# A change to a kernel

A Trainium2 kernel in raw Bass. Each change is traced through the code before it is run; then its result is given, and at the end why.

## The inputs

From the reference program:

~~~python
D_MODEL = 1024
BATCH = 1
SEQ = 512
DEPTH = 1
GRID_W = 64
CTX_LEN = 256
N_HEADS_NA = 8
HEAD_DIM_NA = 64
WIN_H = 8
WIN_W = 16
NA_QCOLS = 16
NA_KCOLS = 32
N_HEADS_MLA = 8
MLA_Q_RANK = 768
MLA_KV_RANK = 256
MLA_NOPE_DIM = 64
MLA_ROPE_DIM = 32
MLA_V_DIM = 64
D_FF = 2816
ROPE_BASE = 10000.0
RMS_EPS = 1e-6
ATTN_QBLOCK = 128
N_MOD = 9
HALF_STEP = 0.5
NA_WIDTH = N_HEADS_NA * HEAD_DIM_NA
MLA_QK_DIM = MLA_NOPE_DIM + MLA_ROPE_DIM
IN_SPLITS = (NA_WIDTH, 2 * NA_WIDTH, 3 * NA_WIDTH, 3 * NA_WIDTH + MLA_Q_RANK,
             3 * NA_WIDTH + MLA_Q_RANK + MLA_KV_RANK,
             3 * NA_WIDTH + MLA_Q_RANK + MLA_KV_RANK + MLA_ROPE_DIM)
IN_COLS = IN_SPLITS[-1] + 2 * D_MODEL
PLE_DIM = 256
ML_HEADS = 4
ML_DQK = 128
ML_DV = 256
ML_CONV = 4
ML_CHUNK = 64
SW_Q_HEADS = 16
SW_KV_HEADS = 4
SW_HEAD_DIM = 64
SW_WINDOW = 128
D_FF_2 = 4 * D_MODEL
EPS = 1e-6
ML_QK_W = ML_HEADS * ML_DQK
ML_V_W = ML_HEADS * ML_DV
SW_Q_W = SW_Q_HEADS * SW_HEAD_DIM
def setup_inputs(seed=0):
    out = dict(first_inputs(seed))
    for name, value in second_inputs(seed + 1).items():
        if name != "x":
            out[name + "_2"] = value
    return out
def setup_inputs(seed=0):
    import zlib
    import numpy as np
    out = dict(_drawn_inputs(seed))
    spreads = {}
    factors = {'norm_g': 4.601,
     'b_gate': 3.954,
     'g_q_lora': 8.0,
     'g_kv_lora': 8.0,
     'rpb': 8.0,
     'mlstm_norm_g_2': 4.099,
     'sinks_2': 36.306,
     'norm_ple_g_2': 35.088}
    for name, (base, spread) in spreads.items():
        noise = np.random.default_rng([zlib.crc32(name.encode()), seed]).standard_normal(out[name].shape)
        drawn = base * np.exp(spread * noise) if base else spread * noise
        out[name] = jnp.asarray(drawn.astype(out[name].dtype))
    for name, factor in factors.items():
        out[name] = (out[name] * factor).astype(out[name].dtype)
    return out
~~~

## The kernel

This version passes the check below. Parts that the changes do not touch are left out, as marked.

~~~python
from contextlib import ExitStack
import numpy as np
import concourse.bass as bass
from concourse import mybir
F32 = mybir.dt.float32
ALU = mybir.AluOpType
ACT = mybir.ActivationFunctionType
AX = mybir.AxisListType
P = 128
D = 1024
KC = D // P
S = 512
# ... lines 13 to 21 left out
ML_Q_RANK, ML_KV_RANK, NOPE, ROPE, V_D = 768, 256, 64, 32, 64
# ... lines 23 to 30 left out
RING = 4
UNIT = 16 * P
# ... lines 33 to 70 left out
HALF = S // 2
THIRDS = T // 2
PHASE = 8
# ... lines 74 to 110 left out
V_DOWN2 = [_downs(DOWN2, 0, 4, True)]
V_UP2.update(_ups(UP2, 16, FF))
V_DOWN2 += [_downs(DOWN2, 1, 4, False), _downs(DOWN2, 2, 3, False)]
# ... lines 114 to 118 left out
V_UP3 = _ups(UP3, 1, 8)
V_DOWN3 = [_downs(DOWN3, 0, 4, False)]
V_UP3.update(_ups(UP3, 8, 12))
V_DOWN3.append(_downs(DOWN3, 1, 4, False))
# ... lines 123 to 128 stand in the diff
TOTALS_2 = [TOTALS_1[-1] + 6 + 4 * n for n in (0, 4, 8, 11)]
TOTALS_M = [TOTALS_2[-1] + 4 * n for n in (1, 2, 3)]
# ... lines 131 to 136 stand in the diff
    places, r = {}, 2
    for v in range(V_FFN1):
        n = 2 if v in V_UP1.values() or v in V_DOWN1[0] else 0 if v in V_DOWN1[3] else 1
        places[v] = range(r, r + n)
        r += n
    return places, r
def copied_upto(v):
    return sum(1 for u in range(v + 1) if FAST[u][2])
ROWS_OF, N_ROWS = _row_places()
def _places(columns):
    at, out = 0, {}
# ... lines 148 to 157 left out
BOTH = [(0, S, 0), (S, T, 1)]
CONTEXT = [(S, T, 1)]
HALVES = [(0, S // 2, 0), (S // 2, S, 0)]
# ... lines 161 to 163 left out
SCALE1, SCALE2, SCALE3, GATE1, GATE2, GATE3 = range(6)
# ... lines 165 to 167 left out
def build(nc, xT, cB, w_ada, params, consts, weights, rpb, pT, out):
    with ExitStack() as ctx:
# ... lines 170 to 175 left out
        bank = ctx.enter_context(nc.psum_tensor("banks", [P, 8, 512], F32))
        x_t = sb("residual", KC * T)
        h_t = sb("normed", KC * T)
        big = sb("big", 20736)
# ... lines 180 to 194 left out
        X = view(x_t, 0, KC, T)
        H = view(h_t, 0, KC, T)
# ... lines 197 to 209 left out
        def con(name, i, n, rows=P):
            return cst[0:rows, CONST[name] + i:CONST[name] + i + n]
        ident, ones = con("ident", 0, P), con("ones", 0, P)
# ... lines 213 to 241 left out
        HR = [view(big, 0, PHASE, S), view(big, 4096, PHASE, S)]
# ... lines 243 to 249 left out
        def row_sum(buffer, rows, i, p, n=1):
# ... lines 251 to 271 left out
            if buffer == 2 and i == 0:
                t, at = (bias_t, 10 * HALF) if p < 2 else (bm_t, 0)
            elif buffer == 1 and i == 3:
# ... lines 275 to 278 left out
                return t[:, at + p % 2 * HALF:at + (p % 2 + n) * HALF].rearrange("p (k t) -> p k t", k=n)
            block = (HT + [TH])[buffer][:, i - 1, :]
            return block[:, p * HALF:(p + n) * HALF].rearrange("p (k t) -> p k t", k=n)
        Y1, Y2 = H[:, :, S:S + HALF], X[:, :, S:S + HALF]
        SQA, SQB = sq_t[:, 0:2 * S], tmp_t[:, 0:2 * S]
# ... lines 284 to 289 stand in the diff
                else:
                    t, at = (big, 19328 + i * kp * P) if i < 2 else (bm_t, 0) if i == 2 else (cst, 2 * P + 4 * THIRDS)
            elif v < V_LATER:
                t, at = big, 15616 + v % 2 * UNIT + i * kp * P
            elif v < V_FFN2 and (v - V_LATER) % 2 == 0:
                t, at = (big, 19712) if i < 2 else (p_sb, 0)
                at += i % 2 * kp * P
            elif v < V_FFN2:
                t, at = big, 13312 + i * kp * P
            elif V_BEFORE2 <= v < V_FFN3:
                t, at = big, 4096 + v % 2 * UNIT + i * kp * P
            else:
                t, at = big, 16384 + v % 2 * UNIT + i * kp * P
            return t[:, at:at + kp * P]
        def tmps(v):
            s = v % 2
            if v < V_FFN1:
                t = (sq_t, tmp_t)[s]
                return [t[:, i * THIRDS:(i + 1) * THIRDS] for i in range(4)] + [rs[:, s * THIRDS:(s + 1) * THIRDS]]
            if v < V_LATER:
                return [sq_t[:, (3 * s + i) * HALF:(3 * s + i + 1) * HALF] for i in range(3)] + [None, None]
            if v < V_FFN2:
                return MERGE1_TMPS[3 * s:3 * s + 3] + [None, None]
            if V_BEFORE2 <= v < V_FFN3:
                return MERGE2_TMPS[3 * s:3 * s + 3] + [None, None]
            return [bias_t[:, (5 * s + i) * HALF:(5 * s + i + 1) * HALF] for i in range(5)]
# ... lines 316 to 328 left out
        unit_begun = sem("unit_begun")
# ... lines 330 to 333 left out
        dve_c, act_c = sem("dve_chain"), sem("act_chain")
        def stages(count, name, *signals):
            shared = {s: sem(f"{name}_{s}") for s in signals}
            return [dict(shared, base=i * KC, turn=i) for i in range(count)]
# ... lines 338 to 350 left out
        late = st("norm_late", "xnew", "sq", "sq_used", "root", "ready", "y_root")
        nmix = [dict(late, base=i * KC, turn=i, scaled_before=i * KC) for i in range(2)]
# ... lines 353 to 357 left out
        ana = st("att_na", "s", "bias", "max", "exp", "inverse", "norm", "t", "tc", "pv", "oc")
        amla = st("att_mla", "s", "max", "exp", "norm", "t", "tc", "pv", "oc")
        asw = st("att_sw", "s", "biased", "max", "norm", "t", "tc", "pv", "oc")
        lora = st("lora", "sq", "sq_used", "root", "normed")
        gen = st("mla_gen", "kr", "kr_roped", "q", "qc", "rot4", "rot", "q_roped", "k", "kc", "v", "vc")
        mrg1, mrg2 = stages(2, "merge", "gate", "free")
        ple = st("ple", "done", "gate", "free")
        conv = st("conv", "raw", "mixed", "ready")
        prj2 = st("proj2", "done", "act", "dve")
        gate = st("gates", "pre", "exp", "lf", "soft", "rows", "cols", "ready")
        ml = st("mlstm", "bcast", "minus_m", "diag", "e", "s", "w", "used", "acc", "num", "sq", "ssq", "total", "root", "head")
        og = st("ogate", "done", "act", "gate", "free")
        sums, sums_c, prod = sem("weight_sums"), sem("weight_sums_chain"), sem("fast_products")
# ... lines 371 to 383 stand in the diff
            at = 5 * FIRST2 * HALF + f * S
            return bias_t[:, at:at + S]
        OUT1_BANK = ((6, 7), (3 * (1 - FIRST2), 3 * (1 - FIRST2) + 1))
        OUT1_SUM, NB_SUM = 3 * FIRST2 + 2, 3 * (1 - FIRST2) + 2
# ... lines 388 to 393 left out
        def grid_cols(rows, first):
            return rows.rearrange("p (r w) -> p r w", w=GRID_W)[:, :, first:first + K_COLS]
# ... lines 396 to 422 left out
        def slot(n, at=0, k=UNIT):
            base = (n % RING) * UNIT + at
            return ring[:, base:base + k]
        def zones(v):
            return [bank[:, 3 * (v % 2) + i, 0:half_of(v)] for i in range(3)]
# ... lines 428 to 431 left out
        def _(sp):
            def claim(n, i=0):
                if n + (0 if isinstance(i, int) else RING) >= RING:
                    sp.wait_ge(unit_begun, i * RING + (n - RING + 2))
            def load(n, unit, i, floats):
# ... lines 437 to 439 left out
                sp.dma_start(slot(n, 0, floats), src[:, 0:floats]).then_inc(landed[n % RING], 16)
# ... lines 441 to 447 left out
            for name, part, first_unit, count, floats in STREAM:
# ... lines 449 to 454 left out
                if count // RING >= 2:
                    whole = count // RING
                    first = 1 if n < RING else 0
# ... lines 458 to 473 left out
        def _(pe):
            def begin(n, i=0):
                pe.wait_ge(landed[n % RING], i * 16 + 16 * (n // RING + 1))
# ... lines 477 to 481 left out
            def sum_squares(g, k, parts, banks, count=KC):
                pe.wait_ge(g["sq"], g["base"] + k + 1)
                for (a, b, _), n in zip(parts, banks):
                    last = nc.tensor.matmul(bank[:, n, 0:b - a], ones, SQ[:, k % 2, a:b],
                                            start=(k == 0), stop=(k == count - 1))
                return last
            def turn_over(count, rows, at=7, width=S):
                for _ in range(count):
                    nc.tensor.matmul(bank[:, at, 0:width], rows[:, 0:P], rows[:, 0:width], start=True, stop=True)
            def norm_sums(g, parts, banks=(6, 5), between=None):
                for k in range(KC):
                    sum_squares(g, k, parts, banks).then_inc(g["sq_used"], 1)
                    if between is not None and k < KC - 1:
                        turn_over(1, between, 7, P)
            def sums_between(g, parts, k):
                for j in SQUARES_AFTER.get(k, ()):
                    sum_squares(g, j, parts, (5,)).then_inc(g["sq_used"], 1)
            def out_halves(name, g, rhs, banks, free, before, merged, between):
                first = SEQ[name]
# ... lines 501 to 518 left out
            def fast(v, rows, buffer, totals=None, freed=None, lead=None, late=None):
                n, kp = unit_of(v)
                za, zb, zc = zones(v)
                w = [weight_sum(v, i, kp) for i in range(4)]
                def raw(m, j):
                    if v in V_VM:
                        return lambda p: slot(n, (2 * p + j) * 256 + m * P, P)
                    return lambda p: slot(n, (m * 2 * kp + 2 * p + j) * P, P)
                def total(i):
                    return lambda p: w[i][:, p * P:(p + 1) * P]
                def rows_raw(j, l):
                    return lambda p: rows[:, 2 * p + j, l * half_of(v):(l + 1) * half_of(v)]
                def rows_total(i):
                    return lambda p: row_sum(buffer, rows, i, p)[:, 0, :]
                def product(z, stationary, moving, opens, begins=False):
                    if v in V_VM:
                        for q in range(2):
                            for p in range(kp):
                                last = nc.tensor.matmul(z[:, q * P:(q + 1) * P], moving(p)[:, q * P:(q + 1) * P],
                                                        stationary(p), start=opens and p == 0 and q == 0,
                                                        stop=p == kp - 1, skip_group_check=True)
                                if begins and p == 0 and q == 0:
                                    last.then_inc(unit_begun, 1)
                        return last.then_inc(prod, 1)
                    for p in range(kp):
                        last = nc.tensor.matmul(z, stationary(p), moving(p),
                                                start=opens and p == 0, stop=p == kp - 1, skip_group_check=True)
                        if begins and p == 0:
                            last.then_inc(unit_begun, 1)
                    return last.then_inc(prod, 1)
                begin(n)
                if v >= 2:
                    pe.wait_ge(c11, copied_upto(v - 2))
                    pe.wait_ge(took, 5 * (v - 1))
                if freed is not None:
                    pe.wait_ge(hid, freed)
# ... lines 555 to 557 left out
                pe.wait_ge(sums, v + 1)
                if totals is not None:
                    pe.wait_ge(hts, totals)
                product(zb, total(1), rows_total(1), True)
                if late is not None:
                    late()
                product(zc, total(0), rows_total(0), True)
                pe.wait_ge(took, 5 * v + 1)
                product(zb, total(2), rows_total(2), False)
                pe.wait_ge(snap, v + 1)
                product(za, raw(0, 1), rows_raw(1, 0), False)
                pe.wait_ge(took, 5 * v + 2)
# ... lines 570 to 575 stand in the diff
                    fast(units["branch", order[0], o], rows_first, buffer, totals[1])
                    fast(units["gate", order[1], o], H, 3)
                    fast(units["branch", order[1], o], rows_second, buffer + 1, totals[2])
            def first_up(n, s, passes):
                begin(n)
                for i, (ready, before, (a, b, _)) in enumerate(passes):
                    for k in range(KC):
                        pe.wait_ge(ready, before + k + 1)
                        for w in range(2):
                            last = mm(bank[:, 3 * s + w, a:b], slot(n, (w * KC + k) * P, P), H[:, k, a:b], k == 0,
# ... lines 586 to 590 left out
            def fast_down(vs, i, hidden, totals):
                pe.wait_ge(hid, hidden)
                for v in vs:
                    fast(v, HR[i % 2], i % 2, totals)
            def squares_total(g):
                pe.wait_ge(g["added"], 2 * g["turn"] + 2)
                nc.tensor.matmul(bank[:, 6, :], ones, SQA[:, 0:S], start=True, stop=False)
                nc.tensor.matmul(bank[:, 6, :], ones, SQA[:, S:2 * S], start=False, stop=False)
                pe.wait_ge(g["done"], 4 * g["turn"] + 4)
                nc.tensor.matmul(bank[:, 6, :], ones, SQB[:, 0:S], start=False, stop=False)
                nc.tensor.matmul(bank[:, 6, :], ones, SQB[:, S:2 * S], start=False, stop=True).then_inc(g["used"], 1)
            def squares_of_both(g):
                def total(rows, part, at, first):
                    a, b, _ = BOTH[part]
                    for k in range(2):
                        last = nc.tensor.matmul(bank[:, at, 0:b - a], ones, rows[:, k * T + a:k * T + b],
                                                start=first and k == 0, stop=not first and k == 1)
                    return last
                pe.wait_ge(g["added"], 2 * g["turn"] + 2)
# ... lines 610 to 612 left out
                pe.wait_ge(g["done"], 4 * g["turn"] + 4)
                total(SQB1, 0, 6, False).then_inc(g["used"], 1)
                total(SQB1, 1, 7, False).then_inc(g["used"], 1)
            def added_sums(g, parts, banks, added):
# ... lines 617 to 619 left out
                pe.wait_ge(g["sq"], g["base"] + KC)
# ... lines 621 to 623 left out
            still = con("cos", 0, S)
            def transposed(at, rows):
                return nc.tensor.transpose(at, rows, ident)
            def attention(g, units, scores, pieces, turn, values, s_freed, t_banks, o_banks, per_out, together,
                          between=None):
# ... lines 629 to 632 left out
                for i in range(units + 3):
# ... lines 634 to 639 left out
                    if 2 <= i < units + 2:
                        u = i - 2
                        pe.wait_ge(g["norm"], u + 1)
# ... lines 643 to 656 left out
            def first_three(g, n, ready):
                def part(units, c, ks):
                    a, b, _ = BOTH[c]
                    for k in ks:
                        if units[0] == 0:
                            pe.wait_ge(ready, c * KC + k + 1)
                        for f in units:
                            for w in range(2):
                                at = first_bank(f, c, w)
                                ins = nc.tensor.matmul(bank[:, at[0], at[1]:at[1] + b - a],
                                                       slot(n + f, (w * KC + k) * P, P), H[:, k, a:b],
                                                       start=k == 0 and (c == 0 or w == 0), stop=k == KC - 1,
                                                       skip_group_check=True)
# ... lines 670 to 774 left out
            nc.tensor.matmul(bank[:, 5, 0:CTX], ones, SQ[:, 0, S:T], start=True, stop=True).then_inc(lora["sq_used"], 1)
# ... lines 776 to 870 left out
            for t in range(NA_HEADS // 2):
                if t >= 2:
                    pe.wait_ge(gen["kc"], t - 1)
                for k in range(KVR):
                    for at, a, b in ((2 * (t % 2), 0, S), (2 * (t % 2) + 1, S, T)):
                        for e in range(2):
                            last = mm(bank[64 * e:64 * e + NOPE, at, 0:b - a],
                                      slot(n, ((2 * t + e) * KVR + k) * NOPE, NOPE), CKV[:, k, a:b], k == 0, k == KVR - 1)
                            if (t, k, a, e) == (0, 0, 0, 0):
                                last.then_inc(unit_begun, 2)
# ... lines 881 to 914 left out
            def beside_out1(o):
                if o == 0:
                    pe.wait_ge(out1["sq_used"], KC - 1)
                    pe.wait_ge(out1["sq"], KC)
# ... lines 919 to 925 left out
            for i, (x, y, _) in enumerate(HALVES):
                for k in range(KC):
# ... lines 928 to 938 left out
                    if i == 0:
                        for j in SQUARES_LATER.get(k, ()):
                            pe.wait_ge(nb["sq"], KC + j + 1)
                            nc.tensor.matmul(bank[:, NB_SUM, 0:HALF], ones, NB_SQ[:, j, :], start=(j == 0),
                                             stop=(j == KC - 1)).then_inc(nb["sq_used"], 1)
            fast_up([V_UP2[f] for f in range(2, 16)], 1, TOTALS_2[0])
# ... lines 945 to 955 stand in the diff
            for i, (x, y, _) in enumerate(HALVES):
                for k in range(KC):
                    pe.wait_ge(nmix[i]["ready"], nmix[i]["scaled_before"] + k + 1)
                    for b in range(4):
                        last = mm(bank[:, b, x:y], slot(n + b // 2, (b % 2 * KC + k) * P, P), H[:, k, x:y], k == 0,
# ... lines 961 to 968 stand in the diff
                    begin(n)
                for k in range(KC):
                    last = mm(bank[:, b, :], slot(n, (b % 2 * KC + k) * P, P), H[:, k, 0:S], k == 0, k == KC - 1,
                              b % 2 == 0 and k == 0)
                last.then_inc(conv["raw"], 1)
            for b in PROJ2:
                n = SEQ["k_sw"] + b // 2
                if b % 2 == 0:
                    begin(n)
# ... lines 978 to 1004 left out
            pe.wait_ge(c11, copied_upto(V_QSW[3]))
            pe.wait_ge(took, 5 * (V_QSW[3] + 1))
# ... lines 1007 to 1175 left out
        def _(act):
# ... lines 1177 to 1183 left out
            def norm_squares(g, parts):
                (a, b, _), = parts
                for k in range(KC):
                    act.wait_ge(g["xnew"], g["base"] + k + 1)
                    if k >= 2:
                        act.wait_ge(g["sq_used"], g["base"] + k - 1)
                    A(SQ[:, k % 2, a:b], X[:, k, a:b], ACT.Square).then_inc(g["sq"], 1)
# ... lines 1191 to 1203 left out
            def halves_root(n, signal):
                inverse_roots(HALVES, [(n, a) for a, _, _ in HALVES], signal, D)
            def norm(g, parts, shift, banks=(6, 5)):
                act.wait_ge(g["sq_used"], g["base"] + KC)
                root(g, parts, banks, g["root"], D)
                if shift is not None:
                    for k in range(KC):
                        for c, (a, b, col) in enumerate(parts):
                            act.wait_ge(g["scaled"], g["base"] + len(parts) * k + c + 1)
                            A(H[:, k, a:b], H[:, k, a:b], ACT.Identity,
                              bias=MODS[:, shift * KC + k, col:col + 1]).then_inc(g["ready"], 1)
            def post_norm(g, prev, parts):
                act.wait_ge(prev["sq_used"], prev["base"] + KC)
                root(g, parts, (4, 5), g["y_root"], D)
                norm_squares(g, parts)
# ... lines 1219 to 1232 left out
            def half_root(n, i, signal):
                inverse_roots(HALVES[i:i + 1], [(n, HALVES[i][0])], signal, D)
            def nb_squares(i, ks):
                x, y, _ = HALVES[i]
# ... lines 1237 to 1245 left out
            def fast_snap(v):
                s1 = tmps(v)[0]
# ... lines 1248 to 1259 left out
            def up2_units(vs):
                for v in vs:
                    u2, g1 = tmps(v)[1], tmps(v)[4]
# ... lines 1263 to 1277 left out
            def last_down(v0, rows, g):
                for m in range(4):
                    fast_snap(v0 + m)
                    if m >= 1:
                        squares(v0, m - 1, rows, g)
                squares(v0, 3, rows, g)
            def squares(v0, m, rows, g):
# ... lines 1285 to 1345 left out
            def ups1(ts):
                for t in ts:
                    v = V_UP1[t]
                    u2, g1 = tmps(v)[1], tmps(v)[4]
# ... lines 1350 to 1424 left out
            for v in range(0, 10, 2):
                act.wait_ge(vt["done"], v + 1)
                A(VN[:, v, :], bank[:, VT_BANK[v % 4], :], ACT.Copy).then_inc(vt["act"], 1)
                if v in (2, 4):
                    A(SQ[:, v // 2 - 1, :], CKV[:, v // 2 - 1, :], ACT.Square).then_inc(lora["sq"], 1)
# ... lines 1430 to 1434 left out
            for i in range(NA_HEADS * N_BLK + 1):
# ... lines 1436 to 1439 left out
                if i >= 1:
                    u = i - 1
                    act.wait_ge(ana["inverse"], u + 1)
                    A(NA_ROWS[:, u % 6, :], NA_ROWS[:, u % 6, :], ACT.Copy,
                      scale=stat_col(u, 3)).then_inc(ana["norm"], 1)
# ... lines 1445 to 1447 left out
            A(KR[NOPE:QK_D, S:T], bank[NOPE:QK_D, 7, 0:CTX], ACT.Copy).then_inc(proj["act"], 1)
            for i in range(6):
                act.wait_ge(gen["q"], i + 1)
                if i % 3 == 2:
                    A(Q_ROPE[:, i // 3, :], bank[:, 6, :], ACT.Copy, scale=QK_D ** -0.5).then_inc(gen["qc"], 1)
# ... lines 1453 to 1501 left out
            root(nbs[1], HALVES[1:2], (NB_SUM,), nb["root"], D)
# ... lines 1503 to 1505 left out
            for m, v in enumerate(V_DOWN2[0]):
                fast_snap(v)
                act.wait_ge(prod, 7 * v + 5)
                A(Y1[:, 2 * m, :], zones(v)[0], ACT.Copy).then_inc(c11, 1)
            up2_units([V_UP2[f] for f in range(16, FF)])
# ... lines 1511 to 1522 stand in the diff
            logs_and_exps()
            act.wait_ge(prj2["done"], 1)
            for q in range(4):
                last = A(KS[64 * (q // 2):64 * (q // 2) + 64, q % 2, :],
                         bank[64 * (q % 2):64 * (q % 2) + 64, PROJ2_BANK[0], :], ACT.Copy, scale=SW_D ** -0.5)
            last.then_inc(prj2["act"], 1)
            act.wait_ge(prj2["done"], 3)
            A(VS[:, 0:2, :], bank[:, PROJ2_BANK[2], :].rearrange("p (t n) -> p t n", t=2),
              ACT.Copy).then_inc(prj2["act"], 1)
            for m, v in enumerate(V_VM):
                fast_snap(v)
                act.wait_ge(prod, 7 * v + 5)
                A(value_rows(m, 0, 0), like(value_rows(m, 0, 0), zones(v)[0]), ACT.Copy).then_inc(c11, 1)
            for m, v in enumerate(V_QSW):
                fast_snap(v)
                act.wait_ge(prod, 7 * v + 5)
                A(QS[:, 2 * m, 0:HALF], zones(v)[0], ACT.Copy).then_inc(c11, 1)
# ... lines 1540 to 1546 left out
            def og_rows(b):
                act.wait_ge(og["done"], b + 1)
                A(OG[b], bank[:, OG_BANK[b], :], ACT.Copy).then_inc(og["act"], 1)
# ... lines 1550 to 1557 left out
            A(ROWS[0:4, 5, :], ROWS[0:4, 5, :], ACT.Ln, bias=con("ones", 0, 1, 4)).then_inc(gate["soft"], 1)
            def minus_maxima(h):
                act.wait_ge(ml["bcast"], 2 * h + 1)
                A(MINUS_M[h % 2], bank[:, 0, :], ACT.Copy, scale=-1.0).then_inc(ml["minus_m"], 1)
# ... lines 1562 to 1574 left out
            for h in range(X_HEADS):
# ... lines 1576 to 1581 left out
                act.wait_ge(ml["used"], 4 * h + 4)
# ... lines 1583 to 1585 left out
                for v in range(2):
                    act.wait_ge(ml["num"], 2 * h + v + 1)
                    A(NUM_SQ[:, v, :], YA[:, 2 * h + v, :], ACT.Square).then_inc(ml["sq"], 1)
# ... lines 1589 to 1592 left out
                act.wait_ge(ml["total"], h + 1)
# ... lines 1594 to 1609 left out
            def nmlp_square(i, o):
# ... lines 1611 to 1614 left out
                A(SQ[:, o % 2, x:y], X[:, o, x:y], ACT.Square).then_inc(g["sq"], 1)
            def nmlp_root(i):
                act.wait_ge(late["sq_used"], nmlp[i]["base"] + KC)
                half_root(6, i, late["root"])
            def embedded(o):
                act.wait_ge(ple["done"], o + 1)
                A(EMB[:, o, :], bank[:, EMB_BANK[o], :], ACT.Copy).then_inc(ple["gate"], 1)
# ... lines 1622 to 1638 left out
            up3_units(range(8, 12), 2)
            for v in V_DOWN3[1]:
                fast_snap(v)
            up3_units(range(12, 16), 3)
            for v in V_DOWN3[2]:
                fast_snap(v)
            last_down(V_DOWN3[3][0], X, sq3)
            act.wait_ge(sq3["used"], 4)
            root(nple, LAT, (6,), nple["root"], D)
            for o in range(KC + 1):
                if o < KC:
                    act.wait_ge(ple["done"], o + 5)
                    if o >= 2:
                        act.wait_ge(nfin["xnew"], nfin["base"] + o - 1)
                    A(TMP5[:, o % 2, :], bank[:, 2 * (o % 2), :], ACT.Sigmoid).then_inc(ple["gate"], 1)
                    if o == KC - 1:
                        logs_and_exps()
                if o >= 1:
# ... lines 1657 to 1660 left out
                    A(SQ[:, k % 2, 0:S], X[:, k, 0:S], ACT.Square).then_inc(nfin["sq"], 1)
            norm(nfin, LAT, None)
        @block.vector
        def _(dve):
            V = nc.vector
            chain = [0]
            def link(ins):
                chain[0] += 1
                ins.then_inc(dve_c, 1)
                dve.wait_ge(dve_c, chain[0])
            def mark(ins):
                chain[0] += 1
                ins.then_inc(dve_c, 1)
                return chain[0]
            def norm(g, parts, scale, shifted):
                dve.wait_ge(g["root"], g["turn"] + len(parts))
                for k in range(KC):
                    for a, b, col in parts:
                        V.scalar_tensor_tensor(H[:, k, a:b], X[:, k, a:b], scale(k, col), rs[:, a:b], ALU.mult,
                                               ALU.mult).then_inc(g["scaled"] if shifted else g["ready"], 1)
            def post_norm(g, parts, gate_row):
                post_root(g, parts)
                post_add(g, parts, gate_row)
            def post_root(g, parts):
                dve.wait_ge(g["y_root"], g["turn"] + len(parts))
            def post_add(g, parts, gate_row):
                marks = {}
                for k in range(KC + 1):
                    if k < KC:
                        if k >= 2:
                            dve.wait_ge(g["xnew"], g["base"] + len(parts) * (k - 1))
                        for a, b, col in parts:
                            marks[k, col] = mark(V.scalar_tensor_tensor(
                                TMP[:, k % 2, a:b], H[:, k, a:b], COEF[:, gate_row, k, col:col + 1], rs[:, a:b],
                                ALU.mult, ALU.mult))
                    if k >= 1:
                        for a, b, col in parts:
                            dve.wait_ge(dve_c, marks[k - 1, col])
                            V.tensor_tensor(X[:, k - 1, a:b], X[:, k - 1, a:b], TMP[:, (k - 1) % 2, a:b],
                                            ALU.add).then_inc(g["xnew"], 1)
# ... lines 1701 to 1712 left out
            def product(g, f, j, parts):
                def hid(a, b):
                    return HID[:, f, a:b] if isinstance(f, int) else \
                        HID[:, bass.ds(f, 1), a:b].rearrange("p o t -> p (o t)")
                n = len(parts)
                dve.wait_ge(g["act"], n * f + 1)
                if n == 2:
                    V.tensor_tensor(hid(0, S), TMP[:, j, 0:S], bank[:, 7 if isinstance(f, int) and f == 2 else 3 * j + 1, :],
                                    ALU.mult)
                    dve.wait_ge(g["act"], n * f + 2)
                    V.tensor_tensor(hid(S, T), TMP[:, j, S:T], bank[:, 3 * j + 2, CTX:2 * CTX],
                                    ALU.mult).then_inc(g["free"], 1)
                else:
                    V.tensor_tensor(hid(0, S), TMP[:, j, 0:S], bank[:, 3 * j + 1, :], ALU.mult).then_inc(g["free"], 1)
            row_sums_done = [0]
            def row_sums_of(buffer, rows, groups, which):
                half = THIRDS if buffer in (9, 10, 11) else HALF
                def raw(j, l, p, n):
                    return rows[:, 2 * p + j:2 * (p + n):2, l * half:(l + 1) * half]
                def each(i, a, b):
                    for p, n in groups(i):
                        V.tensor_tensor(row_sum(buffer, rows, i, p, n), a(p, n), b(p, n),
                                        ALU.subtract).then_inc(hts, 1)
                        row_sums_done[0] += 1
                    return row_sums_done[0]
                def total(i):
                    return lambda p, n: row_sum(buffer, rows, i, p, n)
# ... lines 1740 to 1758 left out
            def fast_heads(v, last22, pair=None, within=None):
                s1, u2, u3, _, _ = tmps(v)
                _, zb, zc = zones(v)
# ... lines 1762 to 1789 left out
            def first_up3(s):
                for w in range(2):
                    dst = HR[0][:, w, :]
                    dve.wait_ge(first_act, 3 + w)
                    ins = V.tensor_tensor(dst, dst, bank[:, 3 * s + w, :], ALU.mult)
# ... lines 1795 to 1797 left out
            def up2_unit(v, f):
                _, u2, u3, x22, g1 = tmps(v)
# ... lines 1800 to 1827 left out
            def down_add(v, o, old1, old2, new1, new2, hidden=None, pair=None, within=None):
                _, u2, u3, x22, _ = tmps(v)
                if hidden is not None:
                    dve.wait_ge(hid, hidden)
                fast_heads(v, x22, pair, within)
                link(V.tensor_tensor(u2, u2, old2[:, o, :], ALU.add))
                mark(V.tensor_tensor(new2[:, o + 1, :], x22, old2[:, o + 1, :], ALU.add))
                dve.wait_ge(prod, 7 * v + 5)
                mark(V.tensor_tensor(new1[:, o, :], zones(v)[0], old1[:, o, :], ALU.add))
                fast_c21(v, u3)
                dve.wait_ge(took, 5 * v + 4)
                mark(V.tensor_tensor(new1[:, o + 1, :], u3, old1[:, o + 1, :], ALU.add))
                fast_c12(v, new2[:, o, :])
            def squares_within(g, m, a, b):
                def add():
                    dve.wait_ge(g["done"], 4 * g["turn"] + m)
                    V.tensor_tensor(a, a, b, ALU.add).then_inc(g["added"], 1)
                return [lambda: None, add] if m >= 2 else None
# ... lines 1846 to 1849 left out
                    V.tensor_copy(added, rows).then_inc(g["sq_used"], 1)
                else:
                    dve.wait_ge(g["sq_used"], g["base"] + o)
                    V.tensor_tensor(added, added, rows, ALU.add).then_inc(g["sq_used"], 1)
# ... lines 1854 to 1856 left out
            def residual_add(i, o):
                x, y, _ = HALVES[i]
# ... lines 1859 to 1863 left out
            def half_square_added(g, i, o):
                x, y, _ = HALVES[i]
# ... lines 1866 to 1868 left out
                    V.tensor_copy(TMP[:, 0, x:y], SQ[:, o % 2, x:y]).then_inc(g["sq_used"], 1)
                else:
                    dve.wait_ge(g["sq_used"], g["base"] + o)
                    V.tensor_tensor(TMP[:, 0, x:y], TMP[:, 0, x:y], SQ[:, o % 2, x:y], ALU.add).then_inc(g["sq_used"], 1)
# ... lines 1873 to 1944 left out
            def shifted_rows(c):
                a, b, _ = BOTH[c]
# ... lines 1947 to 1984 left out
            def up1_units(ts, pairs):
                for t in ts:
                    v = V_UP1[t]
                    _, u2, u3, x22, g1 = tmps(v)
# ... lines 1989 to 2020 left out
            for m, v in enumerate(V_DOWN1[3]):
                down_add(v, 2 * m, Y1F, Y2F, H[:, :, 0:THIRDS], H[:, :, THIRDS:T],
                         within=squares_within(sq1, m, SQA1, SQB1))
# ... lines 2024 to 2058 left out
                            V.tensor_copy(LORA_SUM, LORA_SQ[:, 0, :]).then_inc(lora["sq_used"], 1)
                        else:
                            dve.wait_ge(lora["sq_used"], k)
                            V.tensor_tensor(LORA_SUM, LORA_SUM, LORA_SQ[:, k % 2, :], ALU.add).then_inc(lora["sq_used"], 1)
# ... lines 2063 to 2072 left out
                    V.tensor_tensor(SQ[:, 0, :], SQ[:, 0, :], SQ[:, 1, :], ALU.add).then_inc(lora["sq_used"], 1)
# ... lines 2074 to 2151 left out
            def mla_normalise(u):
                dve.wait_ge(amla["exp"], u + 1)
                link(V.reciprocal(stat_col(u, 3), stat_col(u, 2)))
                V.tensor_scalar(PM[:, u % 3, :], PM[:, u % 3, :], stat_col(u, 3), None, ALU.mult).then_inc(amla["norm"], 1)
# ... lines 2156 to 2170 left out
            post_norm(nbs[1], HALVES[1:2], GATE2)
# ... lines 2172 to 2176 left out
                up2_unit(V_UP2[f], f)
            for m, v in enumerate(V_DOWN2[0]):
                down2_first(v, 2 * m)
            for f in range(16, FF):
# ... lines 2181 to 2192 stand in the diff
                if b >= 2:
                    dve.wait_ge(conv["ready"], b - 1)
                acc = TMP5[:, b % 2, :]
                link(V.tensor_scalar(acc, bank[:, b, :], par("conv", 4 * b + 3), None, ALU.mult))
                for back in range(1, 4):
                    ins = V.scalar_tensor_tensor(acc[:, back:S], bank[:, b, 0:S - back],
# ... lines 2199 to 2202 left out
            dve.wait_ge(late["ready"], 2 * KC)
# ... lines 2204 to 2241 left out
            def gate_sums():
                dve.wait_ge(dve_c, chain[0])
# ... lines 2244 to 2248 left out
            def sw_normalise(u):
# ... lines 2250 to 2258 left out
                ins.then_inc(asw["norm"], 1)
# ... lines 2260 to 2274 left out
            V.tensor_tensor(ROWS[32:36, 4, :], ROWS[0:4, 3, :], ROWS[0:4, 5, :], ALU.add).then_inc(gate["rows"], 1)
# ... lines 2276 to 2302 left out
            for h in range(X_HEADS):
                ml_weights(h, 2)
                ml_weights(h, 3)
                dve.wait_ge(ml["used"], 4 * h + 4)
# ... lines 2307 to 2316 left out
                V.tensor_tensor(SQ5[:, 2, :], bank[:, 1, :], SQ5[:, 2, :], ALU.add).then_inc(ml["total"], 1)
                dve.wait_ge(ml["root"], h + 1)
                dve.wait_ge(ml["num"], 2 * h + 2)
                for v in range(2):
                    ins = V.scalar_tensor_tensor(YA[:, 2 * h + v, :], YA[:, 2 * h + v, :], par("mlstm_g", 2 * h + v),
# ... lines 2322 to 2343 left out
            dve.wait_ge(late["ready"], 4 * KC)
# ... lines 2345 to 2366 left out
        def _(pool):
# ... lines 2368 to 2381 left out
            def weight_sums(v):
                n, kp = unit_of(v)
                if v in V_VM:
                    a11, a12, a21, a22 = (slot(n).rearrange("p (k j m c) -> p k j m c", j=2, m=2, c=P)[:, :, j, m, :]
                                          for m in range(2) for j in range(2))
                else:
                    a11, a12, a21, a22 = (slot(n, m * 2 * kp * P, 2 * kp * P)
                                          .rearrange("p (k j c) -> p k j c", j=2, c=P)[:, :, j, :]
                                          for m in range(2) for j in range(2))
# ... lines 2391 to 2397 stand in the diff
                pool.wait_ge(sums_c, 2 * v + 1)
                T(w[1], a22, w[2], ALU.subtract).then_inc(sums_c, 1)
                pool.wait_ge(sums_c, 2 * v + 2)
                T(w[3], a12, w[1], ALU.subtract).then_inc(sums, 1)
# ... lines 2402 to 2411 left out
            pool.wait_ge(prod, 7 * V_FFN1)
# ... lines 2413 to 2436 left out
            pool.wait_ge(ml["used"], 4 * X_HEADS)
# ... lines 2438 to 2448 left out
def _weights(i):
# ... lines 2450 to 2470 left out
        both = [np.concatenate([g[q * KC:(q + 1) * KC], _tiles(w)], 2) for q, w in ((0, a), (1, b))]
# ... lines 2472 to 2480 left out
    between = np.zeros((D, 28), np.float32)
# ... lines 2482 to 2511 left out
def _consts():
# ... lines 2513 to 2517 left out
    half = ROPE // 4
# ... lines 2519 to 2523 left out
        at = NOPE + axis * 2 * half
# ... lines 2525 to 2575 left out
~~~

## The check

Each version is built for the chip and then run in the instruction-level simulator with its race detector on. The run must end, and the outputs must be finite and agree with the reference within bounds. A version can fail by a data race, a semaphore race, a deadlock, NaN or inf, wrong values, a read of memory that it has not written, or a refusal by the build. The simulator fills memory that was never written with NaN and refuses most reads of bytes that still belong to an earlier tile. The race detector takes semaphore waits and drains, with what follows from them, as order. Queue order serves between TensorE's matmuls and transposes, except in the row-tile case below; on another engine it does not order a compute instruction's write after an earlier compute instruction's read, whatever the distance. It also counts as data races, when nothing orders them, two engines on one PSUM bank and 32-partition quadrant, reads included; two matmuls from different row tiles of one tiling mode into one bank and quadrant; and two Pool instructions in which different Q7 cores both read or both write the same 16 partitions, the cores being counted from each operand's start partition. A wait on an engine's compute instruction covers its earlier compute instructions. Most reads of SBUF or PSUM bytes last written under another tensor's name are refused, padding included.

## Change 1, to the kernel above

~~~diff
--- before.py
+++ after.py
@@ -123,6 +123,11 @@
 V_UP3.update(_ups(UP3, 12, 16))
 V_DOWN3 += [_downs(DOWN3, 2, 4, False), _downs(DOWN3, 3, 4, False)]
 V_END = len(FAST)
+HALVED = V_DOWN2[2]
+HALVED_ORDER = [("first", 0), ("sum1", 0), ("c11", 0), ("sum2", 0), ("first", 1), ("c21", 0), ("sum1", 1), ("c11", 1),
+                ("sum2", 1), ("first", 2), ("c21", 1), ("sum1", 2), ("c11", 2), ("sum2", 2), ("first", 3), ("c21", 2),
+                ("sum1", 3), ("c11", 3), ("sum2", 3), ("c22", 0), ("c21", 3), ("c22", 1), ("c22", 2), ("c22", 3),
+                ("c12", 0), ("c12", 1), ("c12", 2), ("c12", 3)]
 TOTALS_F = [4 + 4 * n for n in (0, 3, 6, 9, 11)]
 TOTALS_P = TOTALS_F[-1] + 6
 TOTALS_1 = [TOTALS_P + 4 * n for n in (1, 2, 3)]
@@ -131,6 +136,12 @@
 TOTALS_3 = [TOTALS_M[-1] + 6 + 4 * n for n in (0, 4, 8, 12, 16)]
 def unit_of(v):
     return FAST[v][0:2]
+def halved_product(name, m):
+    return 7 * HALVED[0] + HALVED_ORDER.index((name, m)) + 1
+def halved_taken(name, m):
+    at = 3 * m + ("sum1", "sum2", "c21").index(name) if name[0] == "s" or name == "c21" else \
+        12 + m + 4 * ("c22", "c12").index(name)
+    return 5 * HALVED[0] + at + 1
 def half_of(v):
     return THIRDS if v < V_FFN1 else HALF
 def _row_places():
@@ -284,6 +295,9 @@
         Y1F, Y2F = X[:, :, 0:THIRDS], X[:, :, THIRDS:T]
         SQA1, SQB1 = big[:, 0:2 * T], big[:, 2 * T:4 * T]
         def weight_sum(v, i, kp):
+            if v in HALVED and i in (0, 3):
+                at = 13312 + (2 * (v - HALVED[0]) + i // 3) * kp * P
+                return big[:, at:at + kp * P]
             if v < V_FFN1:
                 if v % 2 == 0:
                     t, at = big, 17280 + i * kp * P
@@ -371,13 +385,15 @@
         snap, c11, took = sem("first_copied"), sem("c11_taken"), sem("products_taken")
         silued, hid, hts = sem("second_gate"), sem("hidden_done"), sem("row_sums")
         first_done, first_act = sem("first_unit_done"), sem("first_unit_act")
-        sq1, sq2, sq3 = stages(3, "squares", "done", "added", "used")
+        sq1, sq2, sq3 = (dict(sq, turn=turn) for sq, turn in zip(stages(3, "squares", "done", "added", "used"), (0, 1, 3)))
         SQUARES_AFTER = {1: (0,), 2: (1, 2), 3: (3, 4), 4: (5, 6), 5: (7,)}
         SQUARES_LATER = {3: (0, 1), 4: (2, 3, 4), 5: (5, 6, 7)}
         PLE_BANK = (1, 3, 4, 5)
+        MIX_SUM = 7
         EMB = view(cst, 2 * P, 4, S)
         EMB_BANK = (3 * (V_FFN3 % 2) + 1, 3 * (V_FFN3 % 2) + 2, 5 - 3 * (V_FFN3 % 2), 7)
         FIRST2 = (V_UP2[2] + 1) % 2
+        HALVED_BANK = (3 * (HALVED[0] % 2) + 2, 3 * (HALVED[1] % 2) + 2, 3 * (HALVED[0] % 2), 3 * (HALVED[0] % 2) + 1)
         def first2_bank(f, w):
             return 3 * FIRST2 + w if f == 0 else 6 + w
         def first2_rows(f):
@@ -570,6 +586,59 @@
                 product(zb, raw(1, 1), rows_total(3), False)
                 pe.wait_ge(took, 5 * v + 3)
                 product(zc, total(3), rows_raw(1, 1), False)
+            def fast_halved(vs, rows, buffer, totals, between):
+                v0, kp = vs[0], unit_of(vs[0])[1]
+                last_zone = [bank[:, at, 0:HALF] for at in HALVED_BANK]
+                def raw(v, m, j):
+                    n = unit_of(v)[0]
+                    return lambda p: slot(n, (m * 2 * kp + 2 * p + j) * P, P)
+                def total(v, i):
+                    return lambda p: weight_sum(v, i, kp)[:, p * P:(p + 1) * P]
+                def rows_raw(j, l):
+                    return lambda p: rows[:, 2 * p + j, l * HALF:(l + 1) * HALF]
+                def rows_total(i):
+                    return lambda p: row_sum(buffer, rows, i, p)[:, 0, :]
+                def product(z, stationary, moving, opens, begins=False):
+                    for p in range(kp):
+                        last = nc.tensor.matmul(z, stationary(p), moving(p), start=opens and p == 0, stop=p == kp - 1,
+                                                skip_group_check=True)
+                        if begins and p == 0:
+                            last.then_inc(unit_begun, 1)
+                    last.then_inc(prod, 1)
+                def first(m):
+                    v = vs[m]
+                    begin(unit_of(v)[0])
+                    if m < 2:
+                        pe.wait_ge(c11, copied_upto(v - 2))
+                        pe.wait_ge(took, 5 * (v - 1))
+                    product(zones(v)[0], raw(v, 0, 0), rows_raw(0, 0), True)
+                def third(m):
+                    pe.wait_ge(took, halved_taken("sum2", m))
+                    product(zones(vs[m])[1], raw(vs[m], 1, 1), rows_total(3), False)
+                def beyond(m):
+                    product(last_zone[m], total(vs[m], 0), rows_total(0), True)
+                first(0)
+                for m, v in enumerate(vs):
+                    za, zb, _ = zones(v)
+                    pe.wait_ge(sums, v + 1)
+                    pe.wait_ge(hts, totals)
+                    product(zb, total(v, 1), rows_total(1), True, True)
+                    pe.wait_ge(snap, v + 1)
+                    product(za, raw(v, 0, 1), rows_raw(1, 0), False)
+                    pe.wait_ge(took, halved_taken("sum1", m))
+                    product(zb, total(v, 2), rows_total(2), False)
+                    if m < 3:
+                        first(m + 1)
+                    else:
+                        beyond(0)
+                    third(m)
+                beyond(1)
+                beyond(2)
+                between()
+                beyond(3)
+                for m, v in enumerate(vs):
+                    pe.wait_ge(took, halved_taken("c22", m))
+                    product(last_zone[m], total(v, 3), rows_raw(1, 1), False)
             def merge(units, order, totals, rows_first, rows_second, buffer):
                 for o in range(4):
                     fast(units["gate", order[0], o], H, 3, totals[0])
@@ -945,11 +1014,18 @@
             fast_down(V_DOWN2[0], 0, 8, TOTALS_2[1])
             fast_up([V_UP2[f] for f in range(16, FF)])
             fast_down(V_DOWN2[1], 1, 16, TOTALS_2[2])
-            fast_down(V_DOWN2[2], 2, 22, TOTALS_2[3])
-            squares_total(sq2)
-            turn_over(3, still)
-            norm_sums(nmix[0], HALVES[0:1], (5,), still)
-            turn_over(2, still)
+            def half_squares(i):
+                x, y, _ = HALVES[i]
+                pe.wait_ge(sq2["added"], 2 * sq2["turn"] + 2 * (i + 1))
+                pe.wait_ge(sq2["done"], 4 * sq2["turn"] + 4 * (i + 1))
+                for n, rows in enumerate((SQA, SQB)):
+                    for k in range(2):
+                        last = nc.tensor.matmul(bank[:, 6, x:y], ones, rows[:, k * S + x:k * S + y],
+                                                start=(n, k) == (0, 0), stop=(n, k) == (1, 1), skip_group_check=True)
+                last.then_inc(sq2["used"], 1)
+            pe.wait_ge(hid, 22)
+            fast_halved(V_DOWN2[2], HR[0], 0, TOTALS_2[3], lambda: half_squares(0))
+            norm_sums(nmix[0], HALVES[0:1], (MIX_SUM,))
             n = SEQ["qk_m"]
             begin(n)
             begin(n + 1)
@@ -961,8 +1037,11 @@
                                   k == KC - 1, (i, k, b) in ((0, 0, 0), (1, KC - 1, 2)))
                         if i == 1 and k == KC - 1 and b != 2:
                             last.then_inc(conv["raw"], 2 if b == 3 else 1)
+                    if i == 0 and k == 0:
+                        half_squares(1)
                     if i == 0:
-                        sums_between(nmix[1], HALVES[1:2], k)
+                        for j in SQUARES_LATER.get(k, ()):
+                            sum_squares(nmix[1], j, HALVES[1:2], (MIX_SUM,)).then_inc(late["sq_used"], 1)
             for b in range(4, 8):
                 n = SEQ["qk_m"] + b // 2
                 if b % 2 == 0:
@@ -1511,12 +1590,30 @@
             logs_and_exps()
             for v in V_DOWN2[1]:
                 fast_snap(v)
-            last_down(V_DOWN2[2][0], H, sq2)
+            def half_squares(i, m):
+                x, y, _ = HALVES[i]
+                act.wait_ge(took, halved_taken("c12" if i else "c21", m))
+                if m >= 2:
+                    act.wait_ge(sq2["added"], 2 * (sq2["turn"] + i) + m - 1)
+                A((SQA if m == 0 else SQB).rearrange("p (k t) -> p k t", k=2)[:, :, x:y],
+                  H[:, 2 * m:2 * m + 2, x:y], ACT.Square).then_inc(sq2["done"], 1)
+            for m, v in enumerate(HALVED):
+                act.wait_ge(prod, halved_product("first", m))
+                act.wait_ge(took, halved_taken("c21", m - 2) if m >= 2 else 5 * (v - 1))
+                A(tmps(v)[0], zones(v)[0], ACT.Copy).then_inc(snap, 1)
+                if m >= 1:
+                    half_squares(0, m - 1)
+            half_squares(0, 3)
             act.wait_ge(sq2["used"], 3)
-            halves_root(6, late["y_root"])
-            for g, half in zip(nmix, HALVES):
-                norm_squares(g, [half])
-                norm(g, [half], None, (5,))
+            half_root(6, 0, late["y_root"])
+            norm_squares(nmix[0], HALVES[0:1])
+            norm(nmix[0], HALVES[0:1], None, (MIX_SUM,))
+            for m in range(4):
+                half_squares(1, m)
+            act.wait_ge(sq2["used"], 4)
+            half_root(6, 1, late["y_root"])
+            norm_squares(nmix[1], HALVES[1:2])
+            norm(nmix[1], HALVES[1:2], None, (MIX_SUM,))
             for b in range(8):
                 act.wait_ge(conv["mixed"], b + 1)
                 A(QK[:, b, :], TMP5[:, b % 2, :], ACT.Silu).then_inc(conv["ready"], 1)
@@ -2181,12 +2278,53 @@
                 up2_unit(V_UP2[f], f)
             for m, v in enumerate(V_DOWN2[1]):
                 down_add(v, 2 * m, Y1, Y2, Y1, Y2, *((FF, last_pair(FF, 2)) if m == 0 else ()))
-            for m, v in enumerate(V_DOWN2[2]):
-                down_add(v, 2 * m, Y1, Y2, H[:, :, 0:HALF], H[:, :, HALF:S], within=squares_within(sq2, m, SQA, SQB))
+            def half_squares(i, m):
+                x, y, _ = HALVES[i]
+                a, b = (t.rearrange("p (k t) -> p k t", k=2)[:, :, x:y] for t in (SQA, SQB))
+                dve.wait_ge(sq2["done"], 4 * (sq2["turn"] + i) + m + 1)
+                if m >= 2:
+                    dve.wait_ge(sq2["added"], 2 * (sq2["turn"] + i) + m - 1)
+                V.tensor_tensor(a, a, b, ALU.add).then_inc(sq2["added"], 1)
+            def halved_first(m, v):
+                o = 2 * m
+                s1, u2, u3, x22, _ = tmps(v)
+                za, zb, _ = zones(v)
+                dve.wait_ge(dve_c, chain[0])
+                dve.wait_ge(prod, halved_product("sum1", m))
+                dve.wait_ge(snap, v + 1)
+                V.tensor_tensor(u2, zb, s1, ALU.add).then_inc(took, 1)
+                dve.wait_ge(took, halved_taken("sum1", m))
+                mark(V.tensor_tensor(Y2[:, o, :], Y2[:, o, :], u2, ALU.add))
+                dve.wait_ge(prod, halved_product("c11", m))
+                mark(V.tensor_tensor(H[:, o, 0:HALF], za, Y1[:, o, :], ALU.add))
+                dve.wait_ge(prod, halved_product("sum2", m))
+                V.tensor_tensor(u3, zb, s1, ALU.add).then_inc(took, 1)
+                dve.wait_ge(took, halved_taken("sum2", m))
+                mark(V.tensor_tensor(Y2[:, o + 1, :], Y2[:, o + 1, :], u3, ALU.add))
+                mark(V.tensor_tensor(Y1[:, o + 1, :], Y1[:, o + 1, :], s1, ALU.add))
+                dve.wait_ge(dve_c, chain[0])
+                dve.wait_ge(prod, halved_product("c21", m))
+                V.tensor_tensor(H[:, o + 1, 0:HALF], zb, Y1[:, o + 1, :], ALU.add).then_inc(took, 1)
+            def halved_last(name, m):
+                o = 2 * m + (name == "c22")
+                dve.wait_ge(dve_c, chain[0])
+                dve.wait_ge(prod, halved_product(name, m))
+                V.tensor_tensor(H[:, o, HALF:S], bank[:, HALVED_BANK[m], 0:HALF], Y2[:, o, :],
+                                ALU.add).then_inc(took, 1)
+            for m, v in enumerate(HALVED):
+                halved_first(m, v)
+                if m == 2:
+                    half_squares(0, 1)
+            half_squares(0, 2)
+            for m in range(4):
+                halved_last("c22", m)
             post_norm(nmix[0], HALVES[0:1], GATE3)
-            post_root(nmix[1], HALVES[1:2])
+            for m in range(4):
+                halved_last("c12", m)
             norm(nmix[0], HALVES[0:1], plain("mix_g"), False)
-            post_add(nmix[1], HALVES[1:2], GATE3)
+            half_squares(1, 1)
+            half_squares(1, 2)
+            post_norm(nmix[1], HALVES[1:2], GATE3)
             norm(nmix[1], HALVES[1:2], plain("mix_g"), False)
             for b in range(8):
                 dve.wait_ge(conv["raw"], b + 1)
@@ -2391,7 +2529,9 @@
                 w = [weight_sum(v, i, kp).rearrange("p (k c) -> p k c", c=P) for i in range(4)]
                 T = nc.gpsimd.tensor_tensor
                 pool.wait_ge(landed[n % RING], 16 * (n // RING + 1))
-                if v >= 2:
+                if v in HALVED[2:]:
+                    pool.wait_ge(prod, halved_product("sum2", v - HALVED[0] - 2))
+                elif v >= 2:
                     pool.wait_ge(prod, 7 * (v - 1))
                 T(w[2], a11, a21, ALU.subtract).then_inc(sums_c, 1)
                 T(w[0], a21, a22, ALU.add)
~~~

### Trace

1. Hunks in order.
 - Constants: `HALVED = V_DOWN2[2]` (four units, kp = 3), and a 28-entry `HALVED_ORDER`.
 - `halved_product` and `halved_taken` turn names into counts of `prod` and `took`.
 - `weight_sum`: totals 0 and 3 of these units move to `big` at 13312 onward.
 - Stages: `sq1, sq2, sq3` get turns 0, 1, 3. `MIX_SUM = 7` and `HALVED_BANK` are new.
 - TensorE: `fast_halved` is added. `half_squares` replaces `squares_total(sq2)`, on bank 6 by halves. The nmix sums move from bank 5 to bank 7, and the turn-overs go.
 - ScalarE: snaps and half squares replace `last_down(..., sq2)`. There are two root waits, on `used` 3 and 4.
 - VectorE: `halved_first`, `halved_last` and `half_squares` replace the `down_add` loop.
 - Pool: a new wait for `v in HALVED[2:]`.

2. Does the emission order match `HALVED_ORDER`? TensorE issues first(0). Trip 0 is sum1 0, c11 0, sum2 0, first 1, c21 0. Trips 1 and 2 are alike. Trip 3 is sum1 3, c11 3, sum2 3, c22 0, c21 3. Then come c22 1, c22 2, c22 3 and c12 0 to 3. The list reads the same, and 28 = 7*4, so later counts `7 * v` stay right. `took` gets 3 per unit (12), then c22 (4), then c12 (4), which is 20 = 5*4. The index agrees.

3. Are ring slots released too early, since first(m+1) is issued before third(m), which reads the slot of m? `unit_begun` is raised on sum1 of m+1 (`rows_total(1), True, True`), which is after third(m). TensorE matmuls complete in program order, as the Trainium skill's TensorE page says, so the release covers every slot read. Pool's reads are covered by `pe.wait_ge(sums, v + 1)`. Closed.

4. PSUM banks, with HALVED[0] even: zones are 0,1,2 and 3,4,5, and `HALVED_BANK` is (2, 5, 0, 1).
 - first(2) into bank 0: its readers were snap 0 and the c11 0 add. `took` for sum1 1 was waited before it, and VectorE raises that after c21 0. Ordered.
 - beyond(2) into bank 0: third(2) waited for sum2 2, which follows the c11 2 add. Ordered.
 - beyond(3) into bank 1: c21 2 must have been taken. `between()` waits for `done` >= 8, whose last increment comes from ScalarE after `took` c21 3. Ordered.
 - The c12 products wait for c22 taken. Odd parity only swaps the triples.

5. Pool: units m = 2, 3 reuse w[1], w[2] of m = 0, 1, last read by sum2, and the wait is on exactly that. w[0], w[3] take 8*384 = 3072 floats, 13312 to 16384, clear of the 16384 areas and of HR. What else lies in that range is in omitted lines.

6. Squares, counts. `done`: sq1 4, sq2 8, sq3 4. `added`: 2, 4, 2. With turns 0, 1(+1), 3, the waits of `squares_total(sq3)` become `added` >= 8 and `done` >= 16, matching the totals. Half 0: ScalarE m = 2 waits for `added` 3, given by VectorE's half_squares(0, 1) after halved_first(2). halved_first(3) needs only snap 3, issued before that wait. No cycle. Half 1: `added` 5 needs `done` 10 and m = 3 needs `added` 6. The chain advances.

7. Buffer overlap: `product` uses `TMP[:, j, S:T]`, so TMP rows are probably T = 768 apart and TMP row 1 columns 0:256 would be tmp_t[768:1024], inside half 1 of SQB. ScalarE's half_squares(1, m) follow `norm_squares(nmix[0])`, which waits for all eight `xnew`, raised by the adds that read TMP. The same question for SQ row 1 closes by `norm`'s wait on `sq_used`. post_norm(nmix[1]) writes TMP only after `y_root` 2, which follows `used` 4. Closed.

8. Bank 6 half 1: its start clears the bank's bits while half 0 is already summed. ScalarE's root of half 0 reads bank 6 before it raises `done` 9 to 12, and TensorE waits for 12. Bank 7: the nmix[1] sums wait for `sq` 9, which ScalarE issues after reading bank 7. Closed.

9. Does the third shared semaphore, `used`, keep its counts? It is shared by the three dicts and takes no turn. `squares_of_both(sq1)` raises it twice: `total(SQB1, 0, 6, False).then_inc(g["used"], 1)` and the same for bank 7. Before the change, sq2's `squares_total` raised it to 3 and sq3's to 4. That fits `act.wait_ge(sq2["used"], 3)` and the later `act.wait_ge(sq3["used"], 4)`.
 Now sq2's `half_squares` runs twice, `last.then_inc(sq2["used"], 1)` each, so sq2 reaches 3 and then 4. ScalarE takes both: `act.wait_ge(sq2["used"], 3)` and `act.wait_ge(sq2["used"], 4)`. sq3's total now makes 5.

10. Is the later line altered? After `last_down(V_DOWN3[3][0], X, sq3)` the kernel has `act.wait_ge(sq3["used"], 4)` and `root(nple, LAT, (6,), nple["root"], D)`. No hunk touches it. The value 4 was reached long before, so the wait passes at once.

11. Could another order protect that root? ScalarE has just issued the last square, which raises `done` to 16. TensorE's `squares_total` waits for that 16 and only then issues the last two matmuls into `bank[:, 6, :]`. ScalarE's read of bank 6 therefore has no wait on those matmuls. The call of `squares_total` for sq3 is in omitted lines, but the function writes bank 6, and the old count of 4 needed it. The first two matmuls into bank 6 wait only for `added` 8, and the closing two come after ScalarE's own square. The PSUM page of the Trainium skill has such a TensorE write and ScalarE read of one bank and quadrant as a collision.

12. Ranking: the stale `used` wait is certain on every schedule, since nothing orders the read of bank 6 after its writes. The values of the last norm could be wrong too, but the race detector meets the unordered pair first. No cycle, unwritten read or illegal operand was found in the printed lines, and the new block itself holds up. Forecast: a data race on PSUM bank 6 between TensorE's final sq3 sums and ScalarE's root for nple.

Verdict before the run: it fails with a data race (chance of passing: 4 in 100).

### Result

The version failed with a data race.

~~~text
PsumBankConflict: PSUM bank conflict (core 0): Activation READ(banks) and the earlier PE WRITE(banks) both use PSUM bank 6, partitions 0-31, and nothing orders them: the earlier instruction is PE instruction #6204 and engine Activation is only synchronized with PE instructions through #6202.
Prior Instruction I-8739 :  PE Matmult out=[dt.float32@banks_set+3072:[[4096, 128], [1, 512]]] in=[dt.float32@scratch_a_set+512:[[1536, 128], [1, 512]], dt.float32@consts_sb_set+128:[[2400, 128], [1, 128]]] start_tensor_calc=False stop_tensor_calc=False tile_size=(128, 128) tile_position=(0, 0) 
Current Instruction I-11016 : ACT Activation wait:S[squares_used]>=4 out=[dt.float32@rstd_set:[[768, 128], [1, 512]]] in=[dt.float32@banks_set+3072:[[4096, 128], [1, 512]], dt.float32@params_sb_set+354:[[355, 128], [1, 1]], 0.0009765625, 0] func=ActivationFunctionType.Ln  update:S[act_chain]++1
~~~

## Trying a fix

Step 10 found it: the unedited `act.wait_ge(sq3["used"], 4)` is the message's `squares_used` >= 4, which sq2's second half now reaches. ScalarE's Ln (I-11016) then reads bank 6, at +3072, unordered after TensorE #6204 (I-8739), the third of sq3's four sums, while ScalarE is synchronised only through #6202. The wait must count 5.

~~~diff
--- before.py
+++ after.py
@@ -1741,5 +1741,5 @@
                 fast_snap(v)
             last_down(V_DOWN3[3][0], X, sq3)
-            act.wait_ge(sq3["used"], 4)
+            act.wait_ge(sq3["used"], 5)
             root(nple, LAT, (6,), nple["root"], D)
             for o in range(KC + 1):
~~~

`used` is raised twice by sq1, twice by the halves of sq2 and once by sq3, so 5 arrives with the closing matmul into bank 6 and orders the root after all four sums. That matmul needs `done` 16, which ScalarE raised earlier, so no cycle arises. The printed waits on 3 and 4 for sq2 stay right. What remains is a second fault in left-out lines, such as the contents of `big` from 13312, or wrong values hidden by the early stop. Chance of passing: 88 in 100.

The patched version passed the check.

The pass confirms that 5 is a sufficient count. One detail of the try is false: "the third of sq3's four sums". The write reads `scratch_a_set+512` with start and stop False, which fits only the second, `SQA[:, S:2 * S]`. The patch cures the fault and gives up no part of the change. Whether bank 6 is misread without it was not run on a chip.

## Why change 1 failed

The deciding rule is in the check: two engines on one PSUM bank and quadrant need an order. Before the change, the wait on 4 gave it, since sq3's last matmul made the fourth increment. A chip could go wrong too: the Trainium skill's PSUM page says that such accesses at the same time raise an error and mostly give the reader wrong data, and the root could read an unfinished sum.

The trace in hindsight. The forecast was right, and steps 9 to 11 decided it.

One false phrase, in step 6: "halved_first(3) needs only snap 3". It also waits for `prod` on sum1, c11, sum2 and c21 of unit 3, besides `took` and `dve_c`; the absence of a cycle still follows.

Step 11 stresses the "closing two" matmuls; the message names the second of the first pair, which step 11 also lists as ordered only behind `added` 8.

Step 5 is also not quite right that what else lies in 13312 to 16384 is in omitted lines: the printed `weight_sum` puts totals of earlier units there (`big, 13312 + i * kp * P`, and part of the area from 15616). Their products come before the `prod` counts that Pool waits for, so this reuse is ordered. The rest of that range and the sq3 call in step 11 rested on left-out lines; step 7's spacing of TMP was a guess. The patched version, with one number changed, passed, so the simulator raises no objection to the new block.

To carry over. When a change makes one user of a shared, cumulative semaphore increment it more or fewer times, recount every later absolute wait on it, including waits in lines that the diff leaves alone.
